# A change to a kernel

A Trainium2 kernel in raw Bass. Each change is traced through the code before it is run; then its result is given, and at the end why.

## The inputs

From the reference program:

~~~python
D_MODEL = 1024
BATCH = 1
SEQ = 1024
DEPTH = 2
N_META = 16
CONV_CH = 512
CONV_K = 31
ATT_HEADS = 8
HEAD_DIM = 64
ATT_WIDTH = ATT_HEADS * HEAD_DIM
IDX_HEADS = 8
IDX_DIM = 64
TOPK_MAX = 256
Q_BLOCK = 128
ROPE_THETA = 10000.0
AB_SPLIT_WIDTHS = (CONV_CH, CONV_CH, ATT_WIDTH, ATT_WIDTH, ATT_WIDTH, IDX_HEADS * IDX_DIM, IDX_DIM, IDX_HEADS)
RNN_WIDTH = 1280
RNN_BLOCKS = 10
RNN_BLOCK_W = RNN_WIDTH // RNN_BLOCKS
RNN_CONV_K = 4
RG_C = 8.0
N_GROUPS = 4
EXPERTS_PER_GROUP = 8
N_EXPERTS = N_GROUPS * EXPERTS_PER_GROUP
TOP_K_INNER = 2
D_EXPERT = 512
EXPERT_BLOCK = 128
LN_EPS = 1e-5
DN_ALPHA = (2 * DEPTH) ** 0.25
DN_BETA = (8 * DEPTH) ** -0.25
N_EVEN = (DEPTH + 1) // 2
N_ODD = DEPTH // 2
kernel_name = 'hybrid_conv_dsa_rglru_hmoe'
~~~

The reference program's inputs, by name, type and shape:

~~~text
x: float32 [1, 1024, 1024]
meta_tokens: float32 [16, 1024]
ab_w_in: float32 [1, 1024, 3144]
ab_conv_w: float32 [1, 31, 512]
ab_conv_b: float32 [1, 512]
ab_ln_g: float32 [1, 512]
ab_ln_b: float32 [1, 512]
ab_w_out: float32 [1, 1024, 1024]
c_w_in: float32 [1, 1024, 2560]
c_conv_w: float32 [1, 4, 1280]
c_conv_b: float32 [1, 1280]
c_gate_a_w: float32 [1, 10, 128, 128]
c_gate_a_b: float32 [1, 1280]
c_gate_x_w: float32 [1, 10, 128, 128]
c_gate_x_b: float32 [1, 1280]
c_lambda: float32 [1, 1280]
c_w_out: float32 [1, 1280, 1024]
moe_router_group_w: float32 [2, 1024, 4]
moe_router_group_b: float32 [2, 4]
moe_router_expert_w: float32 [2, 1024, 32]
moe_router_expert_b: float32 [2, 32]
moe_w_gate: float32 [2, 32, 1024, 512]
moe_w_up: float32 [2, 32, 1024, 512]
moe_w_down: float32 [2, 32, 512, 1024]
ln_mix_g: float32 [2, 1024]
ln_mix_b: float32 [2, 1024]
ln_ffn_g: float32 [2, 1024]
ln_ffn_b: float32 [2, 1024]
~~~

## The kernel

This version passes the check below. Parts that the changes do not touch are left out, as marked.

~~~python
from contextlib import ExitStack
import numpy as np
import concourse.bass as bass
from concourse import mybir
ALU = mybir.AluOpType
ACT = mybir.ActivationFunctionType
F32 = mybir.dt.float32
F32R = mybir.dt.float32r
BF16 = mybir.dt.bfloat16
I32 = mybir.dt.int32
U32 = mybir.dt.uint32
X = mybir.AxisListType.X
P = 128
D = 1024
KC = D // P
META = 16
SEQ = 1024
T = META + SEQ
TP = 1044
TC = TP // 3
NB = 1 + SEQ // P
CONV_CH, CONV_K = 512, 31
CT = CONV_CH // P
HEADS, HD = 8, 64
TOPK = 256
RNN = 1280
RT = RNN // P
# ... lines 28 to 32 left out
MAXB = -(-(2 * T + NE * (P - 1)) // P)
# ... lines 34 to 38 left out
EARLY_GATES = 2
PAIRS = INDEX_PAIRS + GLU_PAIRS + 4
ROT_PAIRS = PAIRS - GLU_PAIRS
ROT_QI, ROT_KI, ROT_Q, ROT_K = 0, 2, 3, 5
KEY_BITS = 32
# ... lines 44 to 54 stand in the diff
C_ROW = C_IB + MAXB
C_META = C_ROW + 1
# ... lines 57 to 71 left out
class Chain:
    def __init__(self, eng, sem, base=0):
        self.eng, self.sem, self.base, self.n = eng, sem, base, 0
    def link(self, ins):
        self.n += 1
        ins.then_inc(self.sem, 1)
        self.eng.wait_ge(self.sem, self.base + self.n)
class Ctx:
    inner = []
    def __init__(self, nc, part=False):
        self.nc, self.part, self.stack, self.sems = nc, part, ExitStack(), []
# ... lines 83 to 86 left out
    def __exit__(self, *a):
        done = self.stack.__exit__(*a)
# ... lines 89 to 95 left out
    def sb(self, name, shape, dtype=F32, side=None):
        return self.stack.enter_context(self.nc.sbuf_tensor(name, shape, dtype, side=side))
    def ps(self, name, shape):
        return self.stack.enter_context(self.nc.psum_tensor(name, shape, F32))
    def sem(self, name):
        self.sems.append(self.nc.alloc_semaphore(name))
        return self.sems[-1]
# ... lines 103 to 106 left out
def project_pairs(nc, name, hT_hi, hT_lo, w_d, pair0, loops, act_step, step, last_step, steps, store, extra,
                  weights, beside, beside_act, prefetch, behind_act, behind_pool):
    with Ctx(nc) as c:
        raw, w_hi, w_lo = weights
        stages = c.sb(name + "_stage", [P, 2, 2, TP])
        tmp = extra(c)
        ps = [c.ps(name + f"_ps{s}", [P, 3, 512]) for s in range(2)]
        w_loaded = [c.sem(name + f"_w_loaded{s}") for s in range(2)]
        hi_done = [c.sem(name + f"_hi{s}") for s in range(2)]
        lo_done = [c.sem(name + f"_lo{s}") for s in range(2)]
# ... lines 117 to 119 left out
        chain = c.sem(name + "_chain")
# ... lines 121 to 170 left out
        def lows_and_steps(eng):
# ... lines 172 to 175 left out
            def work(kind, p, steps0):
# ... lines 177 to 181 left out
                if kind == 0:
                    eng.wait_ge(stored, p * STORE_INC + STORE_INC)
                ch = Chain(eng, chain, steps0)
                step(eng, ch, kind, stages[:, p % 2, :, :], tmp, p, next_low).then_inc(used, 1)
                assert ch.n == steps[kind]
            eng.sem_inc(used, 1)
            for s in range(2):
                eng.sem_inc(lo_done[s], 1)
# ... lines 190 to 202 left out
        def _(dve):
# ... lines 204 to 206 left out
            last_step(dve, stages[:, (n_pairs - 1) % 2, 0, :], ps[1][:, :, 0:TC], n_pairs - 1).then_inc(finished, 1)
            dve.wait_ge(finished, 1)
        @block.tensor
        def _(pe):
            with pe.Fori(0, n_pairs) as p:
                for s in range(2):
                    pe.wait_ge(lo_done[s], p + 1)
                    pe.wait_ge(taken[s], p + 1)
                    for j in range(3):
                        for k in range(KC):
                            a, m = slice(k * P, (k + 1) * P), slice(j * TC, (j + 1) * TC)
# ... lines 218 to 223 stand in the diff
    def store(eng, t, r, stored):
        for h4 in range(4):
            eng.dma_start(rot_d[bass.ds(r + rot0, 1), h4, :, :, :].rearrange("a h p n -> (a p) h n"),
                          t["ro"][32 * h4:32 * h4 + 32, :, :]).then_inc(stored, 16)
    def act_step(act, kind, stage, ps, s, p):
        fn = ACT.Sigmoid if kind and s == 0 else ACT.Copy
# ... lines 230 to 237 stand in the diff
        ch.link(eng.tensor_tensor(u[:, 1, :], stage[:, 1, :], sin, ALU.mult))
        ch.link(eng.tensor_tensor(ro[:, 0, :], u[:, 0, :], u[:, 1, :], ALU.subtract))
        between()
        eng.tensor_tensor(u[:, 0, :], stage[:, 0, :], sin, ALU.mult)
# ... lines 242 to 249 stand in the diff
PICKED = [b for b in range(NB) if WIDTH[b] > TOPK]
NPICK = len(PICKED)
# ... lines 252 to 263 left out
def index_and_gates(nc, hT_d, hT_hi, hT_lo, w_d, cs, cos_d, sin_d, small, const, logits, rot_d, stage, score, qi, glu, weights, relu_out):
# ... lines 265 to 272 left out
    with Ctx(nc) as c:
        raw, w_hi, w_lo = weights
        ki_hi, ki_lo = c.sb("ki_hi", [P, TP], F32R), c.sb("ki_lo", [P, TP], F32R)
        wi, tail = c.sb("wi", [P, NB, HEADS]), c.sb("ix_tail", [P, HEADS, TAIL])
        bank = c.ps("ix_banks", [P, 8, 512])
# ... lines 278 to 282 left out
        h_hi_done, h_lo_done, w_hi_done, w_lo_done, tile_mm, taken, turned, stored, cs_loaded, small_loaded, zeroed, chain = (
# ... lines 284 to 424 left out
        def _(dve):
# ... lines 426 to 430 left out
            def h_low(k):
                dve.wait_ge(h_hi_done, k + 1)
                dve.tensor_tensor(hT_lo[:, k, :], h_raw[:, k % RAW, :], hT_hi[:, k, :].bitcast(F32), ALU.subtract).then_inc(h_lo_done, 1)
# ... lines 434 to 444 left out
            def q_low(h):
                dve.wait_ge(q_loaded[h // 2], 32)
                dve.tensor_copy(qi[0:64, h, :], qi[0:64, h, :].bitcast(F32)).then_inc(q_copied, 1)
                dve.wait_ge(q_hi_done, h + 1)
# ... lines 449 to 456 stand in the diff
            w_low(0)
            h_low(0)
# ... lines 459 to 476 left out
            dve.tensor_tensor(ki_lo[:], k_raw[:], ki_hi[:].bitcast(F32), ALU.subtract).then_inc(ki_lo_done, 1)
# ... lines 478 to 587 left out
class Keys:
    STEPS = 3
# ... lines 590 to 592 left out
    def in_psum(self, c):
        ps = c.ps("key_ps", [P, 512])
# ... lines 595 to 636 left out
    def count_on_act(self, act, i, step, act_counted, score, junk):
        act.wait_ge(step, i * self.STEPS + (self.BEFORE + 1))
        for b in ON_ACT:
            n = PICKED.index(b)
            at = sum(WIDTH[m] for m in ON_ACT if m < b)
            act.activation(junk[:, at:at + WIDTH[b]], score[:, AT[b]:AT[b] + WIDTH[b]], ACT.Sign, scale=-1.0,
                           bias=self.cand[:, n:n + 1].bitcast(F32), accum_out=self.cnt[:, n:n + 1].bitcast(F32)).then_inc(act_counted, 1)
# ... lines 644 to 646 left out
def project_v(nc, const, hT_hi, hT_lo, raw, loaded, first_chunk, v, score, keys, glu, glu_d, load_first):
    W = HEADS * HD
    with Ctx(nc) as c:
        own_hi, own_lo = c.sb("wv_hi", [P, KC - 1, W], F32R), c.sb("wv_lo", [P, KC - 1, W], F32R)
        hi, lo = ([one] + [own[:, k, :] for k in range(KC - 1)] for one, own in zip(first_chunk, (own_hi, own_lo)))
        z_, eq_, cum_ = c.sb("vs_z", [P, 2, T]), c.sb("vs_eq", [P, T]), c.sb("vs_cum", [P, T])
        masked = c.sb("masked", [P, 1])
# ... lines 654 to 660 stand in the diff
        def halves(b, odd):
            n = toks(b)
            src = ps[b % VB][0:n, :].rearrange("p (t o d) -> p t o d", o=2, d=HD)[:, :, odd, :]
# ... lines 664 to 666 left out
        def row(n):
            b = PICKED[n]
            return b, WIDTH[b], score[:, AT[b]:AT[b] + WIDTH[b]]
# ... lines 670 to 680 stand in the diff
            sp.wait_ge(glu_in, 16 * PH)
        @block.gpsimd
        def _(pool):
            pool.memset(v[:, 0, :, :].bitcast(F32), 0.0).then_inc(v_zero, 1)
# ... lines 685 to 690 stand in the diff
                m, n = slice(tok0(b), tok0(b) + toks(b)), toks(b)
                return mm3(pe, ps[b % VB][0:n, :], (hT_hi[:, k, m], hT_lo[:, k, m]), (hi[k], lo[k]), k == 0, k == KC - 1)
# ... lines 693 to 705 left out
        def _(act):
            def take(b):
# ... lines 708 to 710 left out
                for odd in range(2):
                    src, own, _ = halves(b, odd)
                    act.activation(own, src, ACT.Copy).then_inc(v_hi_done, 1)
# ... lines 714 to 719 left out
            def mask(n):
# ... lines 721 to 723 left out
                act.activation(s, z_[:, n % 2, 0:w], ACT.Identity, bias=masked[:], scale=-NEG).then_inc(mask_done, 1)
# ... lines 725 to 739 left out
        def _(dve):
            ch = Chain(dve, chain)
            def lows(b):
                for odd in range(2):
                    src, own, other = halves(b, odd)
                    dve.wait_ge(v_hi_done, 2 * b + 2)
                    dve.tensor_tensor(other, src, own.bitcast(F32), ALU.subtract).then_inc(v_lo_done, 1)
# ... lines 747 to 773 left out
ORDER = (0, 8, 1, 7, 2, 6, 3, 5, 4)
STEPS = [(h, b) for h in range(HEADS) for b in ORDER]
N = len(STEPS)
PAIR_END = 2 * NB
GROUP = 4
def key_groups(b):
    return [range(j, min(j + GROUP, b + 1)) for j in range(0, b + 1, GROUP)]
AHEAD, EARLY_GROUPS, DEN_AFTER = 3, 2, 2
def group_order():
    at, norm_at, k = [None] * N, [], 0
# ... lines 784 to 793 left out
def denominator_at(n):
    t, g = divmod(n + 1 - DEN_AFTER - PAIR_END, PAIR_END)
    return [(t, g)] if t >= 0 and g < 3 else []
# ... lines 797 to 813 stand in the diff
                sp.dma_start(raw[p0:p0 + 64, j, :], head_rows(rot_d, row, (h, 1))[:, 0, :]).then_inc(loaded, 16)
# ... lines 815 to 824 stand in the diff
        sm, pr = d.sb("sm", [P, 2, T]), d.sb("pr", [P, 2, T])
        pT = d.sb("pT", [P, 2, NB, 2, P], F32R)
        o_low = d.sb("o_low", [P, 2, 2, P])
# ... lines 828 to 836 stand in the diff
        s_ps = d.ps("s_ps", [P, 3 * 512])
        t_ps = [d.ps(f"t_ps{i}", [P, 512]) for i in range(2)]
        o_ps = [d.ps(f"o_ps{i}", [P, 512]) for i in range(2)]
        c_ps = d.ps("c_ps", [P, 512])
        hi0_done, hi_done, lo_done = d.sem("qk_hi0"), d.sem("qk_hi"), d.sem("qk_lo")
# ... lines 842 to 854 stand in the diff
            return o_ps[u % 2][:].rearrange("p (i a q) -> p i a q", i=2, a=2)
        def place(n):
            u = UNITS[UNIT_OF[n]]
            return 0 if len(u) == 1 else int(STEPS[n][1] == max(STEPS[m][1] for m in u))
# ... lines 859 to 861 left out
        def groups(n, early):
            part = slice(0, EARLY_GROUPS) if early else slice(EARLY_GROUPS, None)
            return list(enumerate(key_groups(STEPS[n][1]), at[n]))[part]
        def every(row):
            return row[:].rearrange("p (a n) -> p a n", a=1).broadcast_to([P, W4, NPH])
        block = d.block()
# ... lines 868 to 889 stand in the diff
                sp.dma_start(aT[:, t, :], a_d[P * t:P * (t + 1), :, :].rearrange("c r n -> c (r n)")).then_inc(a_loaded, 16)
            sp.wait_ge(loaded, 64 * HEADS)
            sp.wait_ge(a_loaded, 16 * CT)
        @block.gpsimd
        def _(pool):
            def split(h, part):
                s, j = h % 2, part // 2
                hi, lo, rows = ((qs, qs, slice(64, P)), (k_hi, k_lo, slice(0, P)))[j]
                if part == 0:
                    pool.wait_ge(loaded, 64 * (h + 1))
                    if h >= 2:
                        pool.wait_ge(s_mm, (h - 1) * NB)
                if part % 2 == 0:
                    pool.tensor_scalar(hi[:, s, :], raw[:, j, :], 1.0, None, ALU.mult).then_inc(hi_done, 1)
                else:
                    pool.wait_ge(hi_done, 2 * (h - 1) + j + 1)
# ... lines 906 to 938 stand in the diff
            pool.wait_ge(out_lo, ahead.split)
# ... lines 940 to 969 stand in the diff
                pe.wait_ge(sq_done, t + 1)
                if t == 0:
                    pe.wait_ge(mean_done, 1)
                for i in range(W4):
                    last = pe.matmul(c_ps[:, 0:NPH], phase, spare[:, t % 2, i, :], start=t == 0 and i == 0, stop=t == CT - 1 and i == W4 - 1)
# ... lines 975 to 995 left out
            def values(n):
                h, b = STEPS[n]
                q, u = toks(b), UNIT_OF[n]
                pe.wait_ge(t_free, at[n] + len(key_groups(b)))
# ... lines 1000 to 1005 left out
            def denominators(t, g):
                k, js = norm_at[t][g], key_groups(NB - 1)[g]
                pe.wait_ge(rden_done, t + 1)
                pe.wait_ge(t_free, k - 1)
                for j in js:
                    a, q = (j % GROUP) * P, toks(j)
# ... lines 1012 to 1031 stand in the diff
                    values(n)
                for t, g in denominator_at(n):
                    denominators(t, g)
                if MEAN_AT <= n < MEAN_AT + MEAN_STEPS:
                    means(range((n - MEAN_AT) * CG // MEAN_STEPS, (n + 1 - MEAN_AT) * CG // MEAN_STEPS))
                if VAR_AT <= n < VAR_AT + CT:
# ... lines 1038 to 1059 stand in the diff
                t = n - CENTRE_AT - 1
                if 0 <= t < CT:
                    act.wait_ge(cen_done, t + 1)
                    if t >= 2:
                        act.wait_ge(var_mm, t - 1)
                    act.activation(spare[:, t % 2, :, :], tile(t), ACT.Square).then_inc(sq_done, 1)
# ... lines 1066 to 1069 left out
                if 0 <= t < CT:
                    act.wait_ge(normed, t + 1)
                    act.wait_ge(halved, 1)
                    if t >= 2:
# ... lines 1074 to 1080 stand in the diff
                q, w = toks(b), WIDTH[b]
                act.wait_ge(s_read, n + 1)
                if n >= 2:
                    act.wait_ge(t_mm, at[n - 2] + len(key_groups(STEPS[n - 2][1])))
                act.activation(pr[0:q, n % 2, 0:w], sm[0:q, n % 2, 0:w], ACT.Exp, bias=nmx[0:q, n % 2:n % 2 + 1],
                               scale=-1.0, accum_out=den[0:q, b, h:h + 1]).then_inc(exp_done, 1)
            def p_high(n, early):
# ... lines 1088 to 1090 left out
                for k, js in groups(n, early):
                    act.wait_ge(t_mm, k + 1)
                    rows = key_rows(n)
                    src = t_ps[k % 2][0:rows, 0:len(js) * P].rearrange("p (j q) -> p j q", q=P)[:, :, 0:q]
                    act.activation(pT[0:rows, n % 2, js[0]:js[-1] + 1, 0, 0:q], src, ACT.Copy).then_inc(p_hi_done, 1)
            def o_lows(u):
                h, (m, q, _) = STEPS[UNITS[u][0]][0], rows_of(u)
                own, other = ((slice(0, HD), slice(HD, P)), (slice(HD, P), slice(0, HD)))[h % 2]
                act.wait_ge(pv_mm, UNITS[u][-1] + 1)
# ... lines 1100 to 1116 stand in the diff
            p_high(0, False)
            for n in range(N + 1):
# ... lines 1119 to 1128 left out
        def _(dve):
# ... lines 1130 to 1137 left out
            def p_low(n, early):
# ... lines 1139 to 1141 left out
                for k, js in groups(n, early):
                    dve.wait_ge(p_hi_done, turned_before[n] + k - at[n] + 1)
                    rows = key_rows(n)
                    src = t_ps[k % 2][0:rows, 0:len(js) * P].rearrange("p (j q) -> p j q", q=P)[:, :, 0:q]
                    two = pT[0:rows, n % 2, js[0]:js[-1] + 1, :, 0:q]
                    dve.tensor_tensor(two[:, :, 1, :], src, two[:, :, 0, :].bitcast(F32), ALU.subtract).then_inc(t_free, 1)
# ... lines 1148 to 1173 left out
            def beside(n):
                t = n - CENTRE_AT
                if 0 <= t < CT:
                    dve.wait_ge(mean_done, 1)
                    dve.tensor_tensor(tile(t), tile(t), every(mean), ALU.subtract).then_inc(cen_done, 1)
                if n == VAR_AT + CT:
                    dve.wait_ge(var_mm, CT)
                    dve.tensor_scalar(std, c_ps[:, 0:NPH], 1.0 / CONV_CH, EPS, ALU.mult, ALU.add).then_inc(eps_done, 1)
# ... lines 1182 to 1186 left out
                if 0 <= t < CT:
                    dve.tensor_tensor(tile(t), tile(t), every(mean), ALU.mult).then_inc(normed, 1)
                t = n - OUT_AT
# ... lines 1190 to 1201 stand in the diff
            dve.wait_ge(hi0_done, 1)
            dve.tensor_tensor(qs[64:P, 0, :], raw[64:P, 0, :], qs[64:P, 0, :].bitcast(F32), ALU.subtract).then_inc(lo_done, 1)
            dve.wait_ge(hi0_done, 2)
            dve.tensor_tensor(k_lo[:, 0, :], raw[:, 1, :], k_hi[:, 0, :].bitcast(F32), ALU.subtract).then_inc(lo_done, 1)
# ... lines 1206 to 1245 left out
        self.both, self.run = (c.sb("pick_" + n, [P, NB, NE], BF16, side=RIGHT) for n in ("both", "run"))
# ... lines 1247 to 1278 left out
        last = pe.matmul(out, self.tri[:, 0, :], self.both[:, b, :], start=True, stop=b == first)
# ... lines 1280 to 1283 left out
        sel, at, at_i = work
# ... lines 1285 to 1301 left out
class Ahead:
    def __init__(self, c, name, raw, homes, split):
        self.raw, self.homes, self.split = raw, homes, split
        self.loaded = [c.sem(name + f"_wl{k}") for k in range(len(raw))]
# ... lines 1306 to 1308 left out
    def split_all(self, pool, hi_done, lo_done):
        for k in range(self.split):
            hi, lo = self.homes[k]
            pool.wait_ge(self.loaded[k], 16)
            pool.tensor_scalar(hi, self.raw[k], 1.0, None, ALU.mult).then_inc(hi_done, 1)
            pool.wait_ge(hi_done, k + 1)
            pool.tensor_tensor(lo, self.raw[k], hi.bitcast(F32), ALU.subtract).then_inc(lo_done, 1)
def mix_out(nc, name, const, srcs, w_d, resid_d, gb_d, wr_d, rb_d, h_d, sum_d, logits, picks, first, ahead, first_parts, scratch=None):
# ... lines 1317 to 1324 left out
        at = next(at for at, (_, _, ks, _) in enumerate(src_tiles) if starts[i] < ks.stop)
# ... lines 1326 to 1335 left out
    with Ctx(nc) as c:
        S, H, A = ahead.split, len(ahead.homes), len(ahead.raw)
        own_raw = c.sb(name + "_raw", [P, RAW - A, D]) if A < RAW else None
        raw = [ahead.raw[k] if k < A else own_raw[:, k - A, :] for k in range(RAW)]
# ... lines 1340 to 1349 left out
        loaded = ahead.loaded + [c.sem(name + f"_wl{s}") for s in range(A, RAW)]
# ... lines 1351 to 1356 left out
        w_hi_done, w_lo_done, x_hi_done, x_lo_done, mm, normed, t_mm, t_taken, l_mm, l_done, chain, res_used = (
# ... lines 1358 to 1361 left out
        N = len(blocks)
# ... lines 1363 to 1541 left out
        self.bank = bank
# ... lines 1543 to 1560 left out
class Sums:
    def __init__(self, c, name, raw, sum_d, gb_d, first, out0):
        self.raw, self.sum_d, self.gb_d, self.out0 = raw, sum_d, gb_d, out0
        self.blocks = list(range(first, NB))
        self.gains_loaded = c.sem(name + "gbl")
        self.loaded = [c.sem(name + f"xl{n}") for n in range(len(self.blocks))]
    def rows(self, n):
# ... lines 1568 to 1578 left out
def experts(nc, name, const, picks, h_d, sum_d, wg_d, wu_d, wd_d, first, raw, sums, rest=None):
# ... lines 1580 to 1583 left out
    with Ctx(nc) as c:
# ... lines 1585 to 1610 left out
        gates, is_g, by_slot = t3("_gates", 2), c.sb(name + "_isg", [P, 2, NB, MAXB]), c.sb(name + "_bys", [P, MAXB])
# ... lines 1612 to 1615 left out
        bank = c.ps(name + "banks", [P, 8, 512]) if rest is None else rest.bank
# ... lines 1617 to 1620 left out
        lo_done = [c.sem(name + f"_lo{i}") for i in range(NCH)]
        chain, act_sem, count_mm, rank_mm, rank_read, placed, hot_b, slots_mm, blk_done, blk_mm, listed, indexed, hot_g, by_slot_mm, by_slot_done = (
            c.sem(name + n) for n in ("_c", "_a", "_cm", "_m", "_rr", "_pld", "_hb", "_sm", "_bd", "_bm", "_ls", "_in", "_hg", "_bym", "_byd"))
# ... lines 1624 to 2098 left out
        self.raw, self.w_hi, self.w_lo = raw, hi, lo
        self.bank = c.ps("odd_banks", [P, 8, 512])
        self.ps = [self.bank[:, 3 * s:3 * s + 3, :] for s in range(2)]
        self.w_loaded = [c.sem(f"odd_w_loaded{s}") for s in range(2)]
        self.hi_done, self.lo_done, self.tile_mm = (c.sem("odd_" + n) for n in ("hi", "lo", "mm"))
# ... lines 2104 to 2117 left out
def combine(nc, name, const, sums, out_d, hT_hi, hT_lo, beside, odd):
    blocks, x = sums.blocks, sums.rows
    N = len(blocks)
    with Ctx(nc) as c:
# ... lines 2122 to 2125 left out
        chain, padded, gain_in, var_done, root_done, scales, centred, gained, normed, t_mm, hi_d, lo_d = (
# ... lines 2127 to 2231 left out
def last_norm(nc, name, const, sums, rest, out_d):
    blocks, x = sums.blocks, sums.rows
    N = len(blocks)
    with Ctx(nc) as c:
# ... lines 2236 to 2306 left out
        def _(pool):
# ... lines 2308 to 2310 left out
            def bias(n):
# ... lines 2312 to 2323 left out
LAST_GATES = {len(ODD_TILES) - 2: (18, 20, 24), len(ODD_TILES) - 1: (1, 2, 3)}
def gates_in(n):
    if n in LAST_GATES:
        done = sum(len(steps) for m, steps in LAST_GATES.items() if m < n)
# ... lines 2328 to 2331 left out
def gated_recurrence(nc, const, hT_hi, hT_lo, w_pairs_d, odd, wab, wab_loaded, rp, gate, ahead, w_out_d):
    B_A, B_X, LAM, CB, CW = 0, RT, 2 * RT, 3 * RT, 4 * RT
    NT, NU = len(ODD_TILES), len(GATE_UNITS)
    with Ctx(nc) as c:
# ... lines 2336 to 2338 left out
        ps, lo_done, tile_mm, taken = odd.ps, odd.lo_done, odd.tile_mm, c.sem("odd_taken")
        last_third, third_taken, last_out = c.sem("odd_third"), c.sem("odd_third_taken"), c.sem("rg_last_out")
        g_ps = [odd.bank[:, 6 + s, :] for s in range(2)]
        out_hi, out_lo = c.sem("out1_hi"), c.sem("out1_lo")
        lam_d, neg_d, zero_d, chain = (c.sem("rg_" + n) for n in ("lam", "neg", "z", "ch"))
# ... lines 2344 to 2356 left out
        def _(pe):
            def project(n):
                gates = gates_in(n)
# ... lines 2360 to 2446 left out
        def _(dve):
# ... lines 2448 to 2489 left out
            dve.wait_ge(h_d, RT)
            for j in range(3):
                m = slice(j * TC, min((j + 1) * TC, T))
                dve.wait_ge(third_taken, j + 1)
                dve.tensor_tensor(gate[:, RT - 1, m], tt[:, (RT - 1) % 2, m], gate[:, RT - 1, m], ALU.mult).then_inc(last_out, 1)
            dve.wait_ge(last_out, 3)
        @block.gpsimd
        def _(pool):
# ... lines 2498 to 2501 left out
            def out(t):
                pool.wait_ge(h_d, t + 1)
                pool.wait_ge(taken, 2 * t + 3)
                pool.tensor_tensor(gate[:, t, 0:T], tt[:, t % 2, :], gate[:, t, 0:T], ALU.mult).then_inc(y_d, 1)
# ... lines 2506 to 2514 left out
            pool.wait_ge(y_d, RT - 1)
            pool.wait_ge(out_lo, ahead.split)
def trunk(nc, A, out):
    dram = lambda n, s, d=F32: nc.dram_tensor(n, s, d).ap()
# ... lines 2519 to 2537 stand in the diff
                def load_first(sp):
# ... lines 2539 to 2545 stand in the diff
                        cs = e.sb("cos_sin", [P, 2, TP], side=RIGHT)
                        weights = [e.sb("qki_w_raw", [P, 2, KC * P], side=RIGHT)] + [
                            e.sb("qki_w_" + n, [P, 2, KC * P], F32R, side=RIGHT) for n in ("hi", "lo")]
                        with Ctx(nc) as f:
                            qi = f.sb("qi", [P, HEADS, TP], F32R, side=RIGHT)
                            stage, relu_out = (pre[:, a * TP:(a + 2) * TP].rearrange("p (s n) -> p s n", s=2) for a in (0, 2))
# ... lines 2552 to 2555 left out
                        wv_first, wv_split = [d.sb("wv_first_" + n, [P, HEADS * HD], F32R) for n in ("hi", "lo")], e.sem("wv_split")
# ... lines 2557 to 2561 left out
                        def value_high(act):
                            act.wait_ge(wv_loaded[0], 16)
                            act.activation(wv_first[0][:], wv_raw[:, 0, :], ACT.Copy).then_inc(wv_split, 1)
                        def value_low(pool):
                            pool.wait_ge(wv_split, 1)
                            pool.tensor_tensor(wv_first[1][:], wv_raw[:, 0, :], wv_first[0][:].bitcast(F32), ALU.subtract).then_inc(wv_split, 1)
# ... lines 2568 to 2570 left out
                        def load_wv(sp):
                            for k in range(KC):
                                sp.dma_start(wv_raw[:, k, :], A["wv"][k * P:(k + 1) * P, :]).then_inc(wv_loaded[k], 16)
                        rotary_pairs(nc, "qkg", hT_hi, hT_lo, A["w_even"], INDEX_PAIRS, [(0, PAIRS - INDEX_PAIRS - GLU_PAIRS),
                                     (PAIRS - INDEX_PAIRS - GLU_PAIRS, PAIRS - INDEX_PAIRS - EARLY_GATES)],
                                     cs, rot_d, ROT_Q, glu, weights=weights, beside=search_beside,
                                     beside_act=count_beside, prefetch=load_wv,
                                     behind_act=value_high, behind_pool=value_low)
# ... lines 2579 to 2588 stand in the diff
        with Ctx(nc, part=True) as c:
            with Ctx(nc) as d:
                with Ctx(nc) as e:
# ... lines 2592 to 2599 left out
                    ahead = Ahead(c, "m1", [odd_raw[:, k, :] for k in range(2)], [(odd_hi[:, k, :], odd_lo[:, k, :]) for k in range(2)], 1)
                    def load_odd(sp):
                        for n, (t, s) in enumerate(ODD_TILES[:2]):
                            sp.dma_start(odd_raw[:, n, :], A["w_odd"][t, :, s, :]).then_inc(odd.w_loaded[n], 16)
                        sp.dma_start(wab[:], A["w_rg"]).then_inc(wab_loaded, 16)
# ... lines 2605 to 2609 left out
        with Ctx(nc, part=True) as c:
# ... lines 2611 to 2614 left out
def lay_out(i):
# ... lines 2616 to 2639 left out
    const = np.zeros((P, C_ALL), np.float32)
# ... lines 2641 to 2650 left out
    for first in range(2):
# ... lines 2652 to 2658 left out
    band, c, taps = np.zeros((CG, PH, GC, SHIFTS, PH, GC), np.float32), np.arange(GC), f["ab_conv_w"][0]
# ... lines 2660 to 2665 left out
    A = {
# ... lines 2667 to 2692 left out
~~~

## The check

Each version is built for the chip and then run in the instruction-level simulator with its race detector on. The run must end, and the outputs must be finite and agree with the reference within bounds. A version can fail by a data race, a semaphore race, a deadlock, NaN or inf, wrong values, a read of memory that it has not written, or a refusal by the build. The simulator fills memory that was never written with NaN and refuses most reads of bytes that still belong to an earlier tile. The race detector takes semaphore waits and drains, with what follows from them, as order. Queue order serves between TensorE's matmuls and transposes, except in the row-tile case below; on another engine it does not order a compute instruction's write after an earlier compute instruction's read, whatever the distance. It also counts as data races, when nothing orders them, two engines on one PSUM bank and 32-partition quadrant, reads included; two matmuls from different row tiles of one tiling mode into one bank and quadrant; and two Pool instructions in which different Q7 cores both read or both write the same 16 partitions, the cores being counted from each operand's start partition. A wait on an engine's compute instruction covers its earlier compute instructions. Most reads of SBUF or PSUM bytes last written under another tensor's name are refused, padding included.

## Change 1, to the kernel above

~~~diff
--- before.py
+++ after.py
@@ -44,11 +44,12 @@
 RAW = 4
 PAIR_TILES = 2 * (4 + GLU_PAIRS - EARLY_GATES)
 ROUNDS_AT = [4] + 9 * [1, 2] + [1] + (2 * PAIR_TILES - 19) * [0]
-PH = 4
-NPH, TPH = T // PH, TP // PH
+PH = 8
+NPH = T // PH
 SHIFTS = -(-(CONV_K + PH - 1) // PH)
 CG = CONV_CH * PH // P
 GC = P // PH
+PAD = SHIFTS - 1
 C_ID, C_TRI, C_ONE, C_CAUSAL, C_I32 = 0, 128, 256, 384, 512
 C_I128 = C_I32 + NE
 C_IB = C_I128 + P
@@ -218,6 +219,11 @@
                             last = mm3(pe, ps[s][:, j, 0:TC], (w_hi[:, s, a], w_lo[:, s, a]),
                                        (hT_hi[:, k, m], hT_lo[:, k, m]), k == 0, k == KC - 1)
                     last.then_inc(mm_done[s], 1)
+def glu_tile(glu, t):
+    return glu[:, t * T:(t + 1) * T].rearrange("p (r n) -> p r n", r=PH)
+def phase_runs(a, b):
+    first, last = min(-(-a // PH) * PH, b), b // PH * PH
+    return [(i, j) for i, j in ((a, first), (first, last), (last, b)) if j > i]
 def rotary_pairs(nc, name, hT_hi, hT_lo, w_pairs_d, pair0, loops, cs, rot_d, rot0, glu=None, **kw):
     def extra(c):
         return {"u": c.sb(name + "_u", [P, 2, TP]), "ro": c.sb(name + "_ro", [P, 2, TP])}
@@ -230,8 +236,8 @@
         return act.activation(stage[:, s, :].rearrange("p (j n) -> p j n", j=3), ps[:, :, 0:TC], fn)
     def step(eng, ch, kind, stage, t, p, between=None):
         if kind:
-            tile = glu[:, (p - loops[0][1]) * TP:(p - loops[0][1] + 1) * TP].rearrange("p (r n) -> p r n", r=PH)
-            by_phase = lambda s: stage[:, s, :].rearrange("p (n r) -> p r n", r=PH)
+            tile = glu_tile(glu, p - loops[0][1])
+            by_phase = lambda s: stage[:, s, 0:T].rearrange("p (n r) -> p r n", r=PH)
             return eng.tensor_tensor(tile, by_phase(0), by_phase(1), ALU.mult)
         cos, sin, u, ro = cs[:, 0, :], cs[:, 1, :], t["u"], t["ro"]
         eng.tensor_tensor(u[:, 0, :], stage[:, 0, :], cos, ALU.mult)
@@ -242,8 +248,15 @@
         ch.link(eng.tensor_tensor(u[:, 1, :], stage[:, 1, :], cos, ALU.mult))
         return eng.tensor_tensor(ro[:, 1, :], u[:, 0, :], u[:, 1, :], ALU.add)
     def last_step(eng, gates, ps, p):
-        tile = glu[:, (p - loops[0][1]) * TP:(p - loops[0][1] + 1) * TP].rearrange("p (r j n) -> p r j n", r=PH, j=3)
-        return eng.tensor_tensor(tile, gates.rearrange("p (j n r) -> p r j n", j=3, r=PH), ps.rearrange("p j (n r) -> p r j n", r=PH), ALU.mult)
+        tile = glu_tile(glu, p - loops[0][1])
+        for j in range(3):
+            for a, b in phase_runs(j * TC, min((j + 1) * TC, T)):
+                r, n = a % PH, a // PH
+                rows = min(PH, b - a)
+                by_phase = lambda x: x.rearrange("p (n r) -> p r n", r=rows)
+                last = eng.tensor_tensor(tile[:, r:r + rows, n:n + (b - a) // rows], by_phase(gates[:, a:b]),
+                                         by_phase(ps[:, j, a - j * TC:b - j * TC]), ALU.mult)
+        return last
     project_pairs(nc, name, hT_hi, hT_lo, w_pairs_d, pair0, loops, act_step, step, last_step, [3, 0], store, extra, **kw)
 WIDTH = [tok0(b) + toks(b) for b in range(NB)]
 AT = [sum(WIDTH[:b]) for b in range(NB + 1)]
@@ -449,8 +462,8 @@
                 dve.tensor_tensor(qi[64:P, h, :], qi[64:P, h, :].bitcast(F32), relu_out[64:P, h % 2, :], ALU.subtract
                                   ).then_inc(q_lo_done, 1)
             def multiply(p):
-                tile = glu[:, (CT - EARLY_GATES + p) * TP:(CT - EARLY_GATES + p + 1) * TP].rearrange("p (r n) -> p r n", r=PH)
-                by_phase = lambda s: stage[:, s, :].rearrange("p (n r) -> p r n", r=PH)
+                tile = glu_tile(glu, CT - EARLY_GATES + p)
+                by_phase = lambda s: stage[:, s, 0:T].rearrange("p (n r) -> p r n", r=PH)
                 dve.wait_ge(gate_taken, 6 * (p + 1))
                 dve.tensor_tensor(tile, by_phase(0), by_phase(1), ALU.mult).then_inc(gated, 1)
             dve.memset(logits[:], 0.0).then_inc(zeroed, 1)
@@ -654,7 +667,7 @@
         ones = lambda w: const[:, C_ONE:C_ONE + 1].broadcast_to([P, w])
         ps = [c.ps(f"v_ps{s}", [P, 512]) for s in range(VB)]
         hi_done, lo_done, mm_done, v_hi_done, v_lo_done = (c.sem(n) for n in ("wv_hi_done", "wv_lo_done", "v_mm", "v_hi", "v_lo"))
-        chain, glu_out, glu_in = c.sem("vs_chain"), c.sem("glu_out"), c.sem("glu_in")
+        chain, glu_out, glu_in, glu_padded = c.sem("vs_chain"), c.sem("glu_out"), c.sem("glu_in"), c.sem("glu_padded")
         signed, z_done, mask_done, plain, v_zero = (
             c.sem("vs_" + n) for n in ("signed", "z_done", "mask_done", "plain", "v_zero"))
         block = c.block()
@@ -670,11 +683,10 @@
         @block.sync
         def _(sp):
             for t in range(CT):
-                sp.dma_start(glu_d[P * t:P * (t + 1), :, :], glu[:, t * TP:(t + 1) * TP].rearrange("p (r n) -> p r n", r=PH)
-                             ).then_inc(glu_out, 16)
+                sp.dma_start(glu_d[P * t:P * (t + 1), :, :], glu_tile(glu, t)).then_inc(glu_out, 16)
             sp.wait_ge(glu_out, 16 * CT)
             for r in range(PH):
-                sp.dma_start(glu[GC * r:GC * (r + 1), :].rearrange("p (g n) -> p g n", g=CG),
+                sp.dma_start(glu[GC * r:GC * (r + 1), :].rearrange("p (g n) -> p g n", g=CG)[:, :, PAD:],
                              glu_d.rearrange("(g c) r n -> c g r n", c=GC)[:, :, r, :]).then_inc(glu_in, 16)
             sp.wait_ge(lo_done, KC - 1)
             load_first(sp)
@@ -685,6 +697,9 @@
             for k in range(1, KC):
                 pool.wait_ge(hi_done, k)
                 pool.tensor_tensor(lo[k], raw[:, k, :], hi[k].bitcast(F32), ALU.subtract).then_inc(lo_done, 1)
+            pool.wait_ge(glu_out, 16 * CT)
+            pool.memset(glu[:].rearrange("p (g n) -> p g n", g=CG)[:, :, 0:PAD], 0.0).then_inc(glu_padded, 1)
+            pool.wait_ge(glu_padded, 1)
         @block.tensor
         def _(pe):
             def product(b, k):
@@ -797,17 +812,18 @@
 UNITS = [[n] if n % NB == 0 else [n, n + 1] for n in range(N) if n % NB == 0 or n % NB % 2 == 1]
 UNIT_OF = {n: u for u, ns in enumerate(UNITS) for n in ns}
 PAIR_UNITS = len(UNITS) // (HEADS // 2)
-BANDS, BAND_RING = SHIFTS * 3, 2
-FIRST_TAPS, TAPS_A, TAPS_B = 2 * BANDS, 5, 4
-TAPS = CG * BANDS
-CONV_STEPS = -(-(TAPS - FIRST_TAPS) // (TAPS_A + TAPS_B))
+BAND_RING, RAW_AT = 3, 2 * TP
+FIRST_GROUPS = 3
+GROUP_ROUNDS = [n for n in range(N) if n % 3 != 2][:CG - FIRST_GROUPS]
+GROUP_IN = {n: g for g, n in enumerate(GROUP_ROUNDS, FIRST_GROUPS)}
+CONV_STEPS = GROUP_ROUNDS[-1] + 1
 W4 = CG // CT
-BESIDE_PART = {0: 0, 1: 1, 3: 2}
+HEAD_BEFORE_BAND = {GROUP_IN[n] + BAND_RING: h for h in range(2, HEADS) for n in (NB * (h - 1),) if GROUP_IN.get(n, CG) + BAND_RING < CG}
 MEAN_STEPS = 4
 MEAN_AT, CENTRE_AT, VAR_AT, ROOT_AT, SCALE_AT, SWISH_AT, OUT_AT = (CONV_STEPS + n for n in (1, 6, 8, 13, 15, 17, 18))
 def first_loads(pre, rot_d, band_d, band_loaded, loaded):
     b_raw = pre[:, 0:BAND_RING * SHIFTS * P].rearrange("p (s n) -> p s n", s=BAND_RING)
-    raw = pre[:, BAND_RING * SHIFTS * P:].rearrange("p (s n) -> p s n", s=2)
+    raw = pre[:, RAW_AT:].rearrange("p (s n) -> p s n", s=2)
     def load_head(sp, h):
         for j, row in enumerate((ROT_Q, ROT_K)):
             for p0 in (0, 64):
@@ -815,10 +831,9 @@
     def load_band(sp, g):
         sp.dma_start(b_raw[:, g % BAND_RING, :], band_d[g]).then_inc(band_loaded[g % BAND_RING], 16)
     return b_raw, raw, load_head, load_band
-def attention_and_conv(nc, first, band_loaded, loaded, const, v, score, oT, glu4, cb, lnp, a_d, aT, bands, ahead, w_out_d):
+def attention_and_conv(nc, first, band_loaded, loaded, const, v, score, oT, glu4, cb, lnp, a_d, aT, ahead, w_out_d):
     at, norm_at = group_order()
     turned_before = [sum(len(key_groups(b)) for _, b in STEPS[:n]) for n in range(N + 1)]
-    PAD = SHIFTS - 1
     with Ctx(nc) as d:
         b_raw, raw, read_head, read_band = first
         qs, k_hi, k_lo = (d.sb(n, [P, 2, TP], F32R) for n in ("q_hi_lo", "k_hi", "k_lo"))
@@ -828,9 +843,7 @@
         nmx, warm = d.sb("nmx", [P, 2]), d.sb("exp_warm", [P, 1])
         den, rden = (d.sb(n, [P, NB, HEADS]) for n in ("den", "rden"))
         rden_rows = d.sb("rden_rows", [P, NB, 2, HD])
-        b_hi, b_lo = (b[:].rearrange("p (s n) -> p s n", s=BAND_RING) for b in bands)
         out_hi, out_lo = d.sem("out_hi"), d.sem("out_lo")
-        g_hi, g_lo = (d.sb(n, [P, BAND_RING, PAD + NPH], F32R) for n in ("g4_hi", "g4_lo"))
         spare = d.sb("conv_spare", [P, 2, W4, NPH])
         mean, half = d.sb("conv_mean", [P, NPH]), d.sb("conv_half", [P, 2 * CG])
         std = spare[:, 0, 0, :]
@@ -842,13 +855,17 @@
         s_mm, s_read, exp_done, t_mm, p_hi_done, t_free, pv_mm, low_done, o_added, o_done, rden_one, rden_done, ready = (
             d.sem(n) for n in ("s_mm", "s_read", "exp_done", "t_mm", "p_hi", "t_free", "pv_mm", "o_low", "o_added",
                                "o_done", "rden_one", "rden_done", "at_ready"))
-        g_hi_done, b_hi_done, g_lo_done, b_lo_done, padded, conv_mm, conv_done, a_loaded = (
-            d.sem(n) for n in ("g4_hi_done", "band_hi_done", "g4_lo_done", "band_lo_done", "g4_padded", "conv_mm", "conv_done", "a_loaded"))
+        padded, conv_mm, conv_done, a_loaded = (d.sem(n) for n in ("pT_padded", "conv_mm", "conv_done", "a_loaded"))
         mu_mm, mean_done, cen_done, sq_done, var_mm, eps_done, std_done, rstd_done, normed, halved, turned_on, lined, swished, stored = (
             d.sem(n) for n in ("mu_mm", "mean_done", "cen_done", "sq_done", "var_mm", "eps_done", "std_done", "rstd_done", "conv_normed",
                                "halved", "tanh_done", "lined", "swished", "conv_stored"))
         def tile(t):
-            return glu4[:, W4 * t:W4 * (t + 1), 0:NPH]
+            return glu4[:, W4 * t:W4 * (t + 1), PAD:]
+        def group(g):
+            return glu4[:, g, PAD:]
+        def conv_out(g):
+            bank = (c_ps, *o_ps)[g] if g < FIRST_GROUPS else c_ps
+            return bank[:, 0:NPH]
         def key_rows(n):
             return toks(STEPS[n][1])
         def outputs(u):
@@ -868,22 +885,25 @@
         @block.sync
         def _(sp):
             def load_band(g):
-                sp.wait_ge(b_lo_done, g - BAND_RING + 1)
+                sp.wait_ge(conv_mm, g - BAND_RING + 1)
                 read_band(sp, g)
-            for g in range(BAND_RING, 4):
-                load_band(g)
-            for h in range(1, HEADS):
+            def load_head(h):
                 sp.wait_ge(lo_done, 2 * h)
                 read_head(sp, h)
-                for g in range(min(3 * h + 1, CG), min(3 * h + 4, CG)):
-                    load_band(g)
-            sp.wait_ge(b_lo_done, CG)
+            load_head(1)
+            for g in range(BAND_RING, CG):
+                if g in HEAD_BEFORE_BAND:
+                    load_head(HEAD_BEFORE_BAND[g])
+                load_band(g)
+            sp.wait_ge(conv_mm, CG)
             ahead.load(sp, w_out_d, range(2))
+            for h in range(2 + len(HEAD_BEFORE_BAND), HEADS):
+                load_head(h)
             sp.wait_ge(lo_done, 2 * HEADS)
             ahead.load(sp, w_out_d, range(2, RAW))
             sp.wait_ge(swished, CT)
             for r in range(PH):
-                sp.dma_start(a_d.rearrange("(g c) r n -> c g r n", c=GC)[:, :, r, :], glu4[GC * r:GC * (r + 1), :, 0:NPH]
+                sp.dma_start(a_d.rearrange("(g c) r n -> c g r n", c=GC)[:, :, r, :], glu4[GC * r:GC * (r + 1), :, PAD:]
                              ).then_inc(stored, 16)
             sp.wait_ge(stored, 16 * PH)
             for t in range(CT):
@@ -906,33 +926,17 @@
                     pool.tensor_tensor(lo[rows, s, :], raw[rows, j, :], hi[rows, s, :].bitcast(F32), ALU.subtract
                                        ).then_inc(lo_done, 1)
                     pool.wait_ge(lo_done, 2 * h + j + 1)
-            def lows(g):
-                s = g % BAND_RING
-                pool.wait_ge(g_hi_done, g + 1)
-                pool.tensor_tensor(g_lo[:, s, PAD:], glu4[:, g, 0:NPH], g_hi[:, s, PAD:].bitcast(F32), ALU.subtract
-                                   ).then_inc(g_lo_done, 1)
-                if g == 0:
-                    return
-                pool.wait_ge(b_hi_done, g + 1)
-                pool.wait_ge(b_lo_done, g)
-                pool.tensor_tensor(b_lo[:, s, :], b_raw[:, s, :], b_hi[:, s, :].bitcast(F32), ALU.subtract).then_inc(b_lo_done, 1)
             def line(g):
                 pool.wait_ge(turned_on, g + 1)
-                pool.tensor_scalar(glu4[:, g, 0:NPH], glu4[:, g, 0:NPH], half[:, g:g + 1], half[:, CG + g:CG + g + 1], ALU.mult, ALU.add
+                pool.tensor_scalar(group(g), group(g), half[:, g:g + 1], half[:, CG + g:CG + g + 1], ALU.mult, ALU.add
                                    ).then_inc(lined, 1)
-            lows(0)
-            lows(1)
             pool.tensor_scalar(half[:], lnp[:], 0.5, None, ALU.mult).then_inc(halved, 1)
-            pool.wait_ge(b_lo_done, 2)
+            pool.wait_ge(lo_done, 2)
             for h in range(1, HEADS):
+                if h == HEADS - 1:
+                    ahead.split_all(pool, out_hi, out_lo)
                 for part in range(4):
-                    g = 3 * h - 1 + BESIDE_PART.get(part, CG)
-                    if g < CG:
-                        lows(g)
-                        pool.wait_ge(b_lo_done, g + 1)
                     split(h, part)
-            pool.wait_ge(conv_mm, CG)
-            ahead.split_all(pool, out_hi, out_lo)
             pool.wait_ge(halved, 1)
             for g in range(CG):
                 line(g)
@@ -940,30 +944,19 @@
         @block.tensor
         def _(pe):
             phase = const[:, C_PHASE:C_PHASE + P]
-            def taps(ms):
-                for m in ms:
-                    g, r = divmod(m, BANDS)
-                    if g < FIRST_TAPS // BANDS:
-                        k, part = divmod(r, 2) if r < 2 * SHIFTS else (r - 2 * SHIFTS, 2)
-                    else:
-                        k, part = divmod(r, 3)
-                    s = g % BAND_RING
-                    if r == 0:
-                        pe.wait_ge(g_lo_done, g + 1)
-                        pe.wait_ge(b_hi_done, g + 1)
-                        if g:
-                            pe.wait_ge(conv_done, g)
-                    if part == 2 and k == 0:
-                        pe.wait_ge(b_lo_done, g + 1)
-                    w, a = slice(k * P, (k + 1) * P), slice(PAD - k, PAD - k + NPH)
-                    last = pe.matmul(c_ps[:, 0:NPH], (b_hi, b_hi, b_lo)[part][:, s, w], (g_hi, g_lo, g_hi)[part][:, s, a],
-                                     start=r == 0, stop=r == BANDS - 1)
-                    if r == BANDS - 1:
-                        last.then_inc(conv_mm, 1)
+            def taps(g):
+                s = g % BAND_RING
+                pe.wait_ge(band_loaded[s], 16 * (g // BAND_RING + 1))
+                if g >= FIRST_GROUPS:
+                    pe.wait_ge(conv_done, g)
+                for k in range(SHIFTS):
+                    a = PAD - k
+                    last = pe.matmul(conv_out(g), b_raw[:, s, k * P:(k + 1) * P], glu4[:, g, a:a + NPH], start=k == 0, stop=k == SHIFTS - 1)
+                last.then_inc(conv_mm, 1)
             def means(gs):
                 pe.wait_ge(conv_done, CG)
                 for g in gs:
-                    last = pe.matmul(c_ps[:, 0:NPH], phase, glu4[:, g, 0:NPH], start=g == 0, stop=g == CG - 1)
+                    last = pe.matmul(c_ps[:, 0:NPH], phase, group(g), start=g == 0, stop=g == CG - 1)
                 if g == CG - 1:
                     last.then_inc(mu_mm, 1)
             def variances(t):
@@ -1012,20 +1005,22 @@
                     last = pe.transpose(t_ps[k % 2][:, a:a + q], rden_rows[0:q, j, :, :].rearrange("p a d -> p (a d)"),
                                         const[0:q, C_ID:C_ID + q])
                 last.then_inc(t_mm, 1)
-            pe.wait_ge(padded, 3)
-            taps(range(FIRST_TAPS))
+            for g in range(FIRST_GROUPS):
+                taps(g)
             for n in range(AHEAD):
                 scores(n)
             turned(0, True)
             turned(0, False)
             for n in range(N + 3 * DEN_AFTER):
-                m = FIRST_TAPS + n * (TAPS_A + TAPS_B)
+                three = n + 1 < N and len(key_groups(STEPS[n + 1][1])) > EARLY_GROUPS
                 if n + AHEAD < N:
                     scores(n + AHEAD)
-                taps(range(min(m, TAPS), min(m + TAPS_A, TAPS)))
+                if n in GROUP_IN and not three:
+                    taps(GROUP_IN[n])
                 if n + 1 < N:
                     turned(n + 1, True)
-                taps(range(min(m + TAPS_A, TAPS), min(m + TAPS_A + TAPS_B, TAPS)))
+                if n in GROUP_IN and three:
+                    taps(GROUP_IN[n])
                 if n + 1 < N:
                     turned(n + 1, False)
                 if n < N:
@@ -1038,22 +1033,12 @@
                     variances(n - VAR_AT)
         @block.scalar
         def _(act):
-            def highs(g):
-                s = g % BAND_RING
-                if g >= BAND_RING:
-                    act.wait_ge(conv_mm, g - BAND_RING + 1)
-                act.activation(g_hi[:, s, PAD:], glu4[:, g, 0:NPH], ACT.Copy).then_inc(g_hi_done, 1)
-                act.wait_ge(band_loaded[s], 16 * (g // BAND_RING + 1))
-                act.activation(b_hi[:, s, :], b_raw[:, s, :], ACT.Copy).then_inc(b_hi_done, 1)
             def take_conv(g):
                 act.wait_ge(conv_mm, g + 1)
-                act.activation(glu4[:, g, 0:NPH], c_ps[:, 0:NPH], ACT.Identity, bias=cb[:, g:g + 1]).then_inc(conv_done, 1)
+                act.activation(group(g), conv_out(g), ACT.Identity, bias=cb[:, g:g + 1]).then_inc(conv_done, 1)
             def beside(n):
-                done = lambda n: min(FIRST_TAPS + (n + 1) * (TAPS_A + TAPS_B), TAPS) // BANDS
-                for g in range(done(n - 1), done(n)):
-                    take_conv(g)
-                    if g + BAND_RING < CG:
-                        highs(g + BAND_RING)
+                if n in GROUP_IN:
+                    take_conv(GROUP_IN[n])
                 if n == MEAN_AT + MEAN_STEPS:
                     act.wait_ge(mu_mm, 1)
                     act.activation(mean[:], c_ps[:, 0:NPH], ACT.Copy, scale=1.0 / CONV_CH).then_inc(mean_done, 1)
@@ -1074,7 +1059,7 @@
                         act.wait_ge(swished, t - 1)
                     for i in range(W4):
                         g = W4 * t + i
-                        act.activation(spare[:, t % 2, i, :], glu4[:, g, 0:NPH], ACT.Tanh, bias=half[:, CG + g:CG + g + 1],
+                        act.activation(spare[:, t % 2, i, :], group(g), ACT.Tanh, bias=half[:, CG + g:CG + g + 1],
                                        scale=half[:, g:g + 1]).then_inc(turned_on, 1)
             def exps(n):
                 h, b = STEPS[n]
@@ -1100,17 +1085,14 @@
                 if u >= 2:
                     act.wait_ge(o_done, u - 1)
                 act.activation(o_low[own, u % 2, 0:m, 0:q], outputs(u)[other, 0:m, 0, 0:q], ACT.Copy).then_inc(low_done, 1)
-            highs(0)
-            highs(1)
             act.wait_ge(loaded, 64)
             act.activation(qs[:, 0, :], raw[:, 0, :], ACT.Copy).then_inc(hi0_done, 1)
             act.activation(k_hi[:, 0, :], raw[:, 1, :], ACT.Copy).then_inc(hi0_done, 1)
             act.activation(warm[:], const[:, C_ONE:C_ONE + 1], ACT.Exp)
             act.wait_ge(ready, 1)
-            act.wait_ge(padded, 3)
-            for g in range(FIRST_TAPS // BANDS):
+            act.wait_ge(padded, 1)
+            for g in range(FIRST_GROUPS):
                 take_conv(g)
-                highs(g + BAND_RING)
             exps(0)
             exps(1)
             p_high(0, True)
@@ -1190,12 +1172,8 @@
                 if 0 <= t < CT:
                     dve.wait_ge(lined, W4 * (t + 1))
                     dve.scalar_tensor_tensor(tile(t), spare[:, t % 2, :, :], 1.0, tile(t), ALU.add, ALU.mult).then_inc(swished, 1)
-            for part in (g_hi, g_lo):
-                dve.memset(part[:, :, 0:PAD].bitcast(F32), 0.0).then_inc(padded, 1)
             dve.memset(den[:], 1.0)
             dve.memset(pT[:, :, 0, :, :].bitcast(F32), 0.0).then_inc(padded, 1)
-            dve.wait_ge(b_hi_done, 1)
-            dve.tensor_tensor(b_lo[:, 0, :], b_raw[:, 0, :], b_hi[:, 0, :].bitcast(F32), ALU.subtract).then_inc(b_lo_done, 1)
             for i in range(2):
                 ins = dve.memset(t_ps[i][:], 0.0)
             ins.then_inc(ready, 1)
@@ -2519,19 +2497,20 @@
     rot_d = dram("rot", (ROT_PAIRS, 4, 2, 32, TP))
     h1_d, h2_d, h3_d = dram("h1", (T, D)), dram("h2", (T, D)), dram("h3", (SEQ, D))
     s1_d, s3_d = dram("sum1", (T, D)), dram("sum3", (SEQ, D))
-    glu_d, a_d = dram("glu_rows", (CONV_CH, PH, TPH)), dram("conv_rows", (CONV_CH, PH, NPH))
+    glu_d, a_d = dram("glu_rows", (CONV_CH, PH, NPH)), dram("conv_rows", (CONV_CH, PH, NPH))
     with Ctx(nc, part=True) as g:
         const = g.sb("const", [P, C_ALL])
-        cb, lnp, rp = g.sb("conv_b", [P, CG]), g.sb("lnp", [P, 2 * CG]), g.sb("rp", [P, 8 * RT])
+        rp = g.sb("rp", [P, 8 * RT])
         logits = g.sb("logits", [P, NB, NL])
         wv_loaded = [g.sem(f"wv_loaded{k}") for k in range(KC)]
         band_loaded, qk_loaded = [g.sem(f"band_loaded{i}") for i in range(BAND_RING)], g.sem("qk_loaded")
         with Ctx(nc, part=True) as c:
-            glu = c.sb("glu", [P, CG * TPH])
+            glu = c.sb("glu", [P, CG * (PAD + NPH)])
             score, keys = c.sb("score", [P, AT[-1]]), Keys(c)
             glu4 = glu[:].rearrange("p (g n) -> p g n", g=CG)
             aT = glu[:, 0:CT * T].rearrange("p (t x) -> p t x", t=CT)
-            pre = c.sb("pre", [P, BAND_RING * SHIFTS * P + 2 * TP])
+            pre = c.sb("pre", [P, RAW_AT + 2 * TP])
+            cb, lnp = c.sb("conv_b", [P, CG]), c.sb("lnp", [P, 2 * CG])
             with Ctx(nc) as x:
                 wv_raw = pre[:, 0:KC * HEADS * HD].rearrange("p (k n) -> p k n", k=KC)
                 first = first_loads(pre, rot_d, A["conv_band"], band_loaded, qk_loaded)
@@ -2539,7 +2518,8 @@
                     _, _, load_head, load_band = first
                     load_band(sp, 0)
                     load_head(sp, 0)
-                    load_band(sp, 1)
+                    for g in range(1, BAND_RING):
+                        load_band(sp, g)
                 with Ctx(nc) as d:
                     hT_hi, hT_lo = d.sb("hT_hi", [P, KC, TP], F32R), d.sb("hT_lo", [P, KC, TP], F32R)
                     with Ctx(nc) as e:
@@ -2579,10 +2559,10 @@
                     v = x.sb("v_hi_lo", [P, NB, HEADS, 2 * HD], F32R, side=RIGHT)
                     project_v(nc, const, hT_hi, hT_lo, wv_raw, wv_loaded, [one[:] for one in wv_first], v, score, keys, glu, glu_d, load_first)
                 oT = c.sb("oT", [P, 4, T])
-                bands = [c.sb("band_" + n, [P, BAND_RING * SHIFTS * P], F32R) for n in ("hi", "lo")]
+                homes = [c.sb("out0_" + n, [P, 2, D], F32R) for n in ("hi", "lo")]
                 ahead = Ahead(c, "m0", [pre[:, k * D:(k + 1) * D] for k in range(RAW)],
-                              [tuple(b[:, k * D:(k + 1) * D] for b in bands) for k in range(2)], 2)
-                attention_and_conv(nc, first, band_loaded, qk_loaded, const, v, score, oT, glu4, cb, lnp, a_d, aT, bands, ahead, A["w_out0"])
+                              [tuple(one[:, k, :] for one in homes) for k in range(2)], 2)
+                attention_and_conv(nc, first, band_loaded, qk_loaded, const, v, score, oT, glu4, cb, lnp, a_d, aT, ahead, A["w_out0"])
             picks = Picks(g)
             mix_out(nc, "m0", const, [(aT, CT, True), (oT, 4, False)], A["w_out0"],
                     A["h0"], A["ln_mix0"], A["wr0"], A["rb0"], h1_d, s1_d, logits, picks, 0, ahead, (4, 4), score[:, 0:4 * D])
~~~

### Trace

1. Hunks in order.
 - Constants: PH 4→8; T=1040 gives NPH=130, SHIFTS=ceil(38/8)=5, CG=32, GC=16, PAD=4. TPH goes.
 - `glu_tile`, `phase_runs`, `step`, `last_step`, `multiply`: GLU stored in rows of T.
 - `project_v`: new sem `glu_padded`, DMA destination `[:, :, PAD:]`, Pool memset of pads.
 - Schedule: BAND_RING=3, RAW_AT=2088, GROUP_ROUNDS, HEAD_BEFORE_BAND.
 - Attention: split buffers g_hi/g_lo/b_hi/b_lo and their sems removed; first three groups use c_ps, o_ps[0], o_ps[1]; SP, Pool, PE, ACT and DVE streams altered.
 - `trunk`: glu 4288 columns, pre 4176, `cb`/`lnp` moved to c, homes replace bands.

2. `last_step`, TC=348. j=0: phase_runs(0,348) gives (0,344),(344,348). The second has r=0, n=43, rows=4 and writes tile[0:4,43:44]. j=1: (348,352) has r=4, n=43, rows=4 and writes [4:8,43:44]; (352,696) writes n=44..86. j=2: (696,1040) writes n=87..129. All 8×130 elements are written once, and shapes match (8×43 or 4×1). Operands are one SBUF and one PSUM, legal on VectorE. Does `finished` at 1 suffice for five instructions? It hangs on the last one, and a wait on an engine's compute instruction covers its earlier compute instructions.

3. `step` and `multiply` read stage[:, s, 0:1040] as (n r) with r=8, 130 columns per phase, and write t*1040..(t+1)*1040; the last ends at 4160 < 4288. In bounds.

4. `project_v`. SP writes glu_d [512,8,130] from glu_tile [128,8,130], waits glu_out 64, then for r=0..7 writes partitions 16r..16r+15, 32 groups, columns 4..133 of each 134. Source [16,32,130] matches. Is the Pool memset racing the glu_out reads? `pool.wait_ge(glu_out, 16 * CT)` orders it. Against the glu_in writes it touches columns 0..3 only, which are disjoint. Pool finishes with `glu_padded` at 1, SP with glu_in at 128. Every one of the 4288 columns is then written under the name glu.

5. Layout of pre. Bands take 3×640=1920 columns, below RAW_AT 2088; raw takes 2088..4175, exactly the size 4176. wv_raw needs 4096, and the stages need 4×1044=4176. `load_first` runs after lo_done KC-1, as before. Both ranges fit.

6. Conv taps. For group g, k=0..4, the moving operand is glu4[:, g, 4-k:134-k], 130 columns, pads zero. A causal conv of 31 taps with 8 phases reaches (30+7)//8=4 groups back, so five shifts are complete. Operands are plain fp32 in SBUF, output 130 fp32 in one bank; the kernel already multiplies fp32 `phase` by fp32 glu4. start at k=0, stop at k=4.

7. Banks. Groups 0,1,2 write c_ps, o_ps[0], o_ps[1]. ACT reads each after conv_mm g+1, so no bank is read while written. Group 3 reuses c_ps after conv_done 3. Does `values(0)` write o_ps[0] while ACT still reads it? In round n=0, STEPS[1] has b=8, three key groups, so `taps(3)` stands after turned(1, True) yet before values(0); its `pe.wait_ge(conv_done, g)` with g=3 precedes. o_ps[1] is covered by that same wait. The start flags in `values` are left out; they already faced bits left by the preceding block.

8. Band ring. `load_band(g)` waits conv_mm g-2: g=3 waits 1, so band 0 was consumed; g=31 waits 29, so band 28 was. PE waits 16*(g//3+1) on its own slot's semaphore; the next DMA on that slot starts only after taps on the previous one. No two DMAs share a semaphore in flight, the hazard the Trainium skill's DMA page describes.

9. Is there a deadlock among heads and bands? GROUP_ROUNDS are n=0,1,3,4,…,42 (29 rounds), CONV_STEPS=43. HEAD_BEFORE_BAND: n=9 is index 6, group 9, key 12→h2; n=18→18:h3; 27→24:h4; 36→30:h5; 45 is absent. Head 2 loads after band 11 (conv_mm 9, reached in round 7) and is needed by scores(18) in round 15. Head 3 follows band 17 (conv_mm 15, round 16), needed in round 24; its wait lo_done 6 needs head 2 split, which needs s_mm 9, round 5. Head 4 follows band 23 (conv_mm 21, round 25), needed in 33; lo_done 8 needs s_mm 18, round 14. Head 5 follows band 29 (conv_mm 27, round 34), needed in 42; lo_done 10 needs s_mm 27, round 23. Heads 6 and 7 follow conv_mm 32, round 42, needed in rounds 51 and 60. Band 12 feeds group 12 in round 13, long after head 1 is split. Every wait is met earlier.

10. Pool waits for `ahead` weights before head 7. SP issues `ahead.load(…range(2))` before head 6, so they arrive independently of head 7. These writes cover pre 0..2047, clear of raw at 2088, after conv_mm 32 released the bands. Range(2,4) waits lo_done 16. Homes are separate tensors, first written by split_all.

11. ACT's order inside its loop is left out. Before the change a group ended at the close of TAPS_B in rounds n%3==2, and the next group's first tap sat before turned(n+2, True) needing beside(n). Now conv_mm arrives no later in its round than that point, and the next group's wait on conv_done is at the same or a later place. The dependency is no tighter, so no new cycle arises.

12. Removed waits. PE no longer waits padded 3. Its pads are now from the previous block. pT's zeros: the DVE memset raises padded, ACT waits `padded` 1 before p_high, DVE follows through p_hi_done and PE through t_free. t_ps zeros: ready goes to ACT, then exp_done to PE. Padded now gets one increment and is awaited at 1. Pool's new wait lo_done 2 is met only by the two DVE increments. raw's load for head 1 waits lo_done 2, which implies ACT's hi0_done 2.

13. Taking the group in place: ACT writes group(g) after conv_mm g+1, and only taps(g) read group g. Means wait conv_done 32. MEAN_AT=44, OUT_AT=61 plus 3 is 64 < 72. W4=8, tile and spare are both [P,8,130]; half is [P,64] with indices up to 63.

14. Stored rows [16,32,130] fit a_d; aT takes 4160 columns after stored 128. Block starts 0,16,144,… are multiples of 8, so phase-ordered blocks remain whole. mix_out's view, the cb/lnp loads and host band layout are left out.

15. Space per partition: glu +448 B, pre −864 B, cb and lnp +192 B, homes 16384 against bands 18432, g_hi/g_lo −4288 B, half +128 B. Total use falls in each stage.

16. Weighing: no fault was followed to an end. The riskiest access is the early conv output in o_ps, closed by `pe.wait_ge(conv_done, g)` in taps(3) before values(0); next is the head and band load order, closed by the counts in step 9. The remaining doubt lies in unprinted host layout and phase uses. The forecast is that the version passes.

Verdict before the run: it passes the check (chance of passing: 82 in 100).

### Result

The version passed the check.

## Why change 1 passed

A near version failed with a data race:

~~~text
PsumBankConflict: PSUM bank conflict (core 0): Activation READ(c_ps) and the earlier PE WRITE(c_ps) both use PSUM bank 7, partitions 0-31, and nothing orders them: the earlier instruction is PE instruction #2059 and engine Activation is only synchronized with PE instructions through #2054.
Prior Instruction I-3596 :  PE Matmult out=[dt.float32@c_ps_set+256:[[512, 128], [1, 130]]] in=[dt.float32@glu_set+134:[[4288, 128], [1, 130]], dt.float32@pre_set+1152:[[4176, 128], [1, 128]]] start_tensor_calc=False stop_tensor_calc=True tile_size=(128, 128) tile_position=(0, 0)  update:S[conv_mm]++1
[cut]
~~~

From that version to this one (the hunks that bear on the fault; 4 others are left out):

~~~diff
--- before.py
+++ after.py
@@ -813,10 +813,11 @@
 UNIT_OF = {n: u for u, ns in enumerate(UNITS) for n in ns}
 PAIR_UNITS = len(UNITS) // (HEADS // 2)
-BAND_RING, CONV_SLOTS, RAW_AT = 3, 2, 2 * TP
-FIRST_TAPS, TAPS_A, TAPS_B = BAND_RING * SHIFTS, 2, 2
-TAPS = CG * SHIFTS
-CONV_STEPS = -(-(TAPS - FIRST_TAPS) // (TAPS_A + TAPS_B))
+BAND_RING, RAW_AT = 3, 2 * TP
+FIRST_GROUPS = 3
+GROUP_ROUNDS = [n for n in range(N) if n % 3 != 2][:CG - FIRST_GROUPS]
+GROUP_IN = {n: g for g, n in enumerate(GROUP_ROUNDS, FIRST_GROUPS)}
+CONV_STEPS = GROUP_ROUNDS[-1] + 1
 W4 = CG // CT
-HEAD_BEFORE_BAND = {7 * (h - 1): h for h in range(2, HEADS) if 7 * (h - 1) < CG}
+HEAD_BEFORE_BAND = {GROUP_IN[n] + BAND_RING: h for h in range(2, HEADS) for n in (NB * (h - 1),) if GROUP_IN.get(n, CG) + BAND_RING < CG}
 MEAN_STEPS = 4
 MEAN_AT, CENTRE_AT, VAR_AT, ROOT_AT, SCALE_AT, SWISH_AT, OUT_AT = (CONV_STEPS + n for n in (1, 6, 8, 13, 15, 17, 18))
@@ -864,6 +865,6 @@
             return glu4[:, g, PAD:]
         def conv_out(g):
-            at = g % CONV_SLOTS * (512 // CONV_SLOTS)
-            return c_ps[:, at:at + NPH]
+            bank = (c_ps, *o_ps)[g] if g < FIRST_GROUPS else c_ps
+            return bank[:, 0:NPH]
         def key_rows(n):
             return toks(STEPS[n][1])
@@ -944,15 +945,13 @@
         def _(pe):
             phase = const[:, C_PHASE:C_PHASE + P]
-            def taps(ms):
-                for m in ms:
-                    g, k = divmod(m, SHIFTS)
-                    s, a = g % BAND_RING, PAD - k
-                    if k == 0:
-                        pe.wait_ge(band_loaded[s], 16 * (g // BAND_RING + 1))
-                        if g >= CONV_SLOTS:
-                            pe.wait_ge(conv_done, g - CONV_SLOTS + 1)
+            def taps(g):
+                s = g % BAND_RING
+                pe.wait_ge(band_loaded[s], 16 * (g // BAND_RING + 1))
+                if g >= FIRST_GROUPS:
+                    pe.wait_ge(conv_done, g)
+                for k in range(SHIFTS):
+                    a = PAD - k
                     last = pe.matmul(conv_out(g), b_raw[:, s, k * P:(k + 1) * P], glu4[:, g, a:a + NPH], start=k == 0, stop=k == SHIFTS - 1)
-                    if k == SHIFTS - 1:
-                        last.then_inc(conv_mm, 1)
+                last.then_inc(conv_mm, 1)
             def means(gs):
                 pe.wait_ge(conv_done, CG)
~~~

The easiest break was PSUM bank sharing between TensorE writing one conv group and ScalarE draining another. In `taps`, `pe.wait_ge(conv_done, g)` holds every group from 3 on until ScalarE has taken all earlier groups out of their banks. Groups 0 to 2 need no such wait, because `(c_ps, *o_ps)[g]` gives each its own bank. `taps(3)` comes before `values(0)`, so its wait for 3 also frees both `o_ps` banks.

The near version put two groups in one bank (`g % CONV_SLOTS * (512 // CONV_SLOTS)`) and waited only for `g - CONV_SLOTS + 1`, with no wait for groups 0 and 1. The printed write is group 1's last tap: `c_ps_set+256` is slot 1, `glu_set+134` is group 1 at a=0, and `pre_set+1152` is 640+512, k=4. ScalarE was ordered only through #2054, five matmuls before #2059 and so likely the end of group 0. The read is therefore likely `take_conv(0)`.

The rule is printed in the check and in the message: two engines on one bank and quadrant need an order, whatever the columns. The Trainium skill's PSUM page reports the same collision at disjoint columns on trn2, with status 1004 and mostly wrong data for the reader. The near version on a chip is not run.

The trace in hindsight. The forecast was right. Step 7 decided it: one bank for each of the first three groups, and `conv_done` 3 before both `c_ps` reuse and `values(0)`. Recounts agree: 29 rounds ending at 42, head keys 12, 18, 24 and 30, bands in 1920 columns below 2088, and 4288 glu columns.



Steps 7, 11 and 14 leaned partly on left-out lines: the start flags in `values`, ACT's loop order, and the host band layout with `mix_out`'s view. The pass settles those doubts for the simulator and this input; it settles nothing about the chip.

To carry over. When a change lets matmuls run ahead of the engine that drains their output, check that each group that is drained while later ones are written has its own PSUM bank (or at least its own quadrant of one), not just its own columns, and that the reuse wait covers every earlier read of that bank.
